# A change to a kernel

A Trainium2 kernel in Tile. Each change is traced through the code before it is run; then its result is given, and at the end why.

## The inputs

From the reference program:

~~~python
D_MODEL = 1024
BATCH = 1
SEQ = 2048
DEPTH = 2
N_MIXERS = 2
N_ATTN_LAYERS = (DEPTH + 1) // 2
N_POOL_LAYERS = DEPTH // 2
N_HEADS = 16
QK_NOPE_DIM = 64
QK_ROPE_DIM = 32
V_HEAD_DIM = 64
Q_LORA_RANK = 256
KV_LORA_RANK = 128
ROPE_THETA = 10000.0
Q_BLOCK = 128
POOL_WINDOWS = (2, 4, 8, 16)
N_POOL_GROUPS = 4
POOL_GROUP_DIM = D_MODEL // N_POOL_GROUPS
N_EXPERT_GROUPS = 8
EXPERTS_PER_GROUP = 8
N_EXPERTS = N_EXPERT_GROUPS * EXPERTS_PER_GROUP
TOP_K_IN_GROUP = 2
D_EXPERT = 256
EXPERT_BLOCK = 128
DEEPNORM_ALPHA = (2 * DEPTH) ** 0.25
DEEPNORM_BETA = (8 * DEPTH) ** -0.25
LN_EPS = 1e-5
RMS_EPS = 1e-6
kernel_name = 'mla_pool_hier_moe_deepnorm'
_drawn_inputs = setup_inputs
def setup_inputs(seed: int = 0) -> dict:
    key = jax.random.key(seed)
    ks = jax.random.split(key, 24)
    f32 = jnp.float32
    nrm = lambda k, shape, s: jax.random.normal(k, shape, f32) * s
    LAT = Q_LORA_RANK + KV_LORA_RANK + QK_ROPE_DIM
    return {
        'x': jax.random.normal(ks[0], (BATCH, SEQ, D_MODEL), f32),
        'positions': (jnp.arange(SEQ, dtype=jnp.int32)[None, :]
                      + jax.random.randint(ks[1], (BATCH, 1), 0, 4096, dtype=jnp.int32)),
        'ln_g': 1.0 + nrm(ks[2], (DEPTH, 2, D_MODEL), 0.02),
        'ln_b': nrm(ks[3], (DEPTH, 2, D_MODEL), 0.02),
        'mla_w_in': nrm(ks[4], (N_ATTN_LAYERS, D_MODEL, LAT), D_MODEL ** -0.5),
        'mla_q_norm': 1.0 + nrm(ks[5], (N_ATTN_LAYERS, Q_LORA_RANK), 0.02),
        'mla_w_uq': nrm(ks[6], (N_ATTN_LAYERS, Q_LORA_RANK, N_HEADS * (QK_NOPE_DIM + QK_ROPE_DIM)), Q_LORA_RANK ** -0.5),
        'mla_kv_norm': 1.0 + nrm(ks[7], (N_ATTN_LAYERS, KV_LORA_RANK), 0.02),
        'mla_w_ukv': nrm(ks[8], (N_ATTN_LAYERS, KV_LORA_RANK, N_HEADS * (QK_NOPE_DIM + V_HEAD_DIM)), KV_LORA_RANK ** -0.5),
        'mla_w_o': nrm(ks[9], (N_ATTN_LAYERS, N_HEADS * V_HEAD_DIM, D_MODEL), (N_HEADS * V_HEAD_DIM) ** -0.5 * DEEPNORM_BETA),
        'pool_w': nrm(ks[10], (N_POOL_LAYERS, N_POOL_GROUPS, POOL_GROUP_DIM, POOL_GROUP_DIM), POOL_GROUP_DIM ** -0.5 * DEEPNORM_BETA),
        'pool_b': nrm(ks[11], (N_POOL_LAYERS, D_MODEL), 0.02),
        'pool_scale': 1.0 + nrm(ks[12], (N_POOL_LAYERS, D_MODEL), 0.1),
        'moe_w_grp': nrm(ks[13], (DEPTH, D_MODEL, N_EXPERT_GROUPS), D_MODEL ** -0.5),
        'moe_b_grp': nrm(ks[14], (DEPTH, N_EXPERT_GROUPS), 0.01),
        'moe_w_exp': nrm(ks[15], (DEPTH, D_MODEL, N_EXPERTS), D_MODEL ** -0.5),
        'moe_b_exp': nrm(ks[16], (DEPTH, N_EXPERTS), 0.01),
        'moe_w1': nrm(ks[17], (DEPTH, N_EXPERTS, D_MODEL, D_EXPERT), D_MODEL ** -0.5),
        'moe_w3': nrm(ks[18], (DEPTH, N_EXPERTS, D_MODEL, D_EXPERT), D_MODEL ** -0.5),
        'moe_w2': nrm(ks[19], (DEPTH, N_EXPERTS, D_EXPERT, D_MODEL), D_EXPERT ** -0.5 * DEEPNORM_BETA),
    }
def setup_inputs(seed=0):
    import zlib
    import numpy as np
    out = dict(_drawn_inputs(seed))
    spreads = {}
    factors = {'mla_q_norm': 8.0,
     'mla_kv_norm': 8.0,
     'pool_b': 3.723,
     'moe_b_grp': 7.327,
     'moe_b_exp': 26.989}
    for name, (base, spread) in spreads.items():
        noise = np.random.default_rng([zlib.crc32(name.encode()), seed]).standard_normal(out[name].shape)
        drawn = base * np.exp(spread * noise) if base else spread * noise
        out[name] = __import__('jax').numpy.asarray(drawn.astype(out[name].dtype))
    for name, factor in factors.items():
        out[name] = (out[name] * factor).astype(out[name].dtype)
    return out
~~~

## The kernel

This version passes the check below. Parts that the changes do not touch are left out, as marked.

~~~python
import math
from contextlib import ExitStack
import numpy as np
import concourse.bass as bass
import concourse.tile as tile
from concourse import mybir
F32 = mybir.dt.float32
F32R = mybir.dt.float32r
BF16 = mybir.dt.bfloat16
I32 = mybir.dt.int32
U32 = mybir.dt.uint32
AF = mybir.ActivationFunctionType
ALU = mybir.AluOpType
AX = mybir.AxisListType
PSUM = bass.MemoryType.PSUM
DRAM = bass.MemoryType.DRAM
P = 128
S = 2048
D = 1024
NT = S // P
# ... lines 21 to 40 left out
NG = 8
NJ = 8
F = 256
# ... lines 44 to 49 left out
QL = 256
# ... lines 51 to 53 left out
TB = 512
# ... lines 55 to 58 left out
LN_EPS = 1e-5
ALPHA = 4 ** 0.25
TWO_PI = 2 * math.pi
PI_LO = 3.1415925
def groups():
# ... lines 64 to 77 left out
    work = mid.pop(0)
    for i in range(len(big)):
        for part in (small, big, mid if i % 3 == 1 else []):
            if part:
                work = work + part.pop(0)
# ... lines 83 to 85 left out
GROUPS, WORK = groups()
G = len(GROUPS)
LINE = list(dict.fromkeys(p for g in WORK for p, _ in GROUPS[g]))
ENDS = [max(i for i, g in enumerate(WORK) if any(x == p for x, _ in GROUPS[g])) for p in LINE]
def block_runs():
# ... lines 91 to 98 left out
    for (_, j, q), run in found.items():
        ps, gs = [p for p, _ in run], [g for _, g in run]
# ... lines 101 to 106 left out
def make_consts(tc, pool):
    nc = tc.nc
    c = Consts()
    c.ident = pool.tile([P, P], F32, name="ident")
    nc.gpsimd.memset(c.ident, 1.0)
    nc.gpsimd.affine_select(c.ident, c.ident, pattern=[[-1, P]], compare_op=ALU.is_equal, fill=0.0,
                            base=0, channel_multiplier=1)
# ... lines 114 to 131 left out
    c.half = pool.tile([P, 2], F32, name="half")
# ... lines 133 to 138 left out
def run_slots(starts):
    starts = {k: list(v) for k, v in starts.items()}
    active = []
    slot = min(starts)
    while active or any(k >= slot for k in starts):
        active += starts.pop(slot, [])
        for g in list(active):
            try:
                next(g)
            except StopIteration:
                active.remove(g)
        slot += 1
# ... lines 151 to 161 left out
def rsqrt(nc, pool, v):
    e, n = nc.vector, v.shape[1]
    y = pool.tile([P, n], I32, name="rsq_y", bufs=4)
    e.tensor_scalar(y, v.bitcast(I32), -0.5, 1597463007.0, op0=ALU.mult, op1=ALU.add)
    yf = y.bitcast(F32)
    h = pool.tile([P, n], F32, name="rsq_h", bufs=4)
    e.tensor_scalar(h, v, -0.5, None, op0=ALU.mult)
    t = pool.tile([P, n], F32, name="rsq_t", bufs=4)
    for i in range(3):
        if n == 1:
            e.tensor_scalar(t, yf, yf, h, op0=ALU.mult, op1=ALU.mult)
        else:
            e.tensor_tensor(t, yf, yf, op=ALU.mult)
            e.tensor_tensor(t, t, h, op=ALU.mult)
        e.scalar_tensor_tensor(v if i == 2 else yf, t, 1.5, yf, op0=ALU.add, op1=ALU.mult)
# ... lines 177 to 221 left out
def projections(tc, c, I, QN, QR, K, KR, V, CS, after):
    nc = tc.nc
    with ExitStack() as ctx, ExitStack() as ctxa:
        pa = ctxa.enter_context(tc.tile_pool(name="pj0", bufs=2, reuse_waits="tile"))
        psa = ctxa.enter_context(tc.tile_pool(name="pj_ps0", bufs=2, space=PSUM, reuse_waits="tile"))
        p1 = ctx.enter_context(tc.tile_pool(name="pj1", bufs=1, side="right", reuse_waits="tile"))
        p2 = ctx.enter_context(tc.tile_pool(name="pj2", bufs=2, side="right", reuse_waits="tile"))
        ps = ctx.enter_context(tc.tile_pool(name="pj_ps", bufs=2, side="right", space=PSUM, reuse_waits="tile"))
        xr = {}
        def load_x(t):
            xr[t] = pa.tile([P, ND, 256], F32, name="xr")
            for j in range(2 if t == 0 else 1):
                sl = slice(j * P, (j + 1) * P) if t == 0 else slice(0, 256)
# ... lines 235 to 257 left out
        def latents(t):
            b, tt = divmod(t, TB // P)
            if t % 2 == 0 and t > 0:
                yield from load_x(t)
            yield from wait_stages(4)
# ... lines 263 to 275 left out
            sq = pa.tile([P, QL], F32, name="sq", bufs=1)
# ... lines 277 to 280 left out
            rs = pa.tile([P, 2], F32, name="rs")
# ... lines 282 to 299 left out
            sl = slice(tt * P, (tt + 1) * P)
            for i in range(3):
                nc.scalar.activation(cH[:, i, sl], pc[:, i, :], AF.Copy, scale=gq[:, i:i + 1])
            yield
            for i in range(3):
                nc.vector.scalar_tensor_tensor(cL[:, i, sl], pc[:, i, :], gq[:, i:i + 1], cH[:, i, sl].bitcast(F32),
                                               op0=ALU.mult, op1=ALU.subtract)
            nc.vector.tensor_copy(kr[:, sl], pc[:DR, 3, :])
        def proj(b, col, w, ks, c0):
            cH, cL, kr = cc[b]
            pt = ps.tile([P, TB], F32, name="pt", bufs=4)
            n = 0
            cs = slice(col * P, (col + 1) * P)
# ... lines 313 to 331 left out
        def key_rope(b, tb):
            ky = p2.tile([P, TB], F32, name="qy")
            yield from rope(ky[:DR], cc[b][2], DR, tb)
# ... lines 335 to 343 left out
        def query_rope(b, tb, i):
# ... lines 345 to 347 left out
            yield from rope(y, pt, P, tb)
            nc.sync.dma_start(QR[4 * i:4 * i + 4, :, tb].rearrange("h d t -> (h d) t"), y)
        def value(b, tb, tt):
            cH, cL, kr = cc[b]
            v = p2.tile([P, H * DV], F32, name="v")
            sl = slice(tt * P, (tt + 1) * P)
            pvs = []
            for j in range(2):
                pv = ps.tile([P, TB], F32, name="pt", bufs=4)
                pvs.append(pv)
                cs = slice(H * DN + j * TB, H * DN + (j + 1) * TB)
                for n, (a, w) in enumerate(((cH, wkv[0]), (cL, wkv[0]), (cH, wkv[1]))):
                    nc.tensor.matmul(pv, a[:, 2, sl], w[:, 0, cs], start=(n == 0), stop=(n == 2))
# ... lines 361 to 363 left out
            t0 = b * TB + tt * P
            nc.sync.dma_start(V[t0:t0 + P, :], v)
        def jobs(b):
            tb = slice(b * TB, (b + 1) * TB)
# ... lines 368 to 375 left out
        def at(slot, g):
            starts.setdefault(slot, []).append(g)
        at(0, load_x(0))
        at(0, wsplit(win, I["w_in"]))
        for t in range(4):
            at(4 + 4 * t, latents(t))
        at(ROPE_AT, rope_stages)
        at(10, wsplit(wkv, I["w_ukv"], nc.gpsimd))
        at(14, wsplit(wuq, I["w_uq"], nc.gpsimd))
        base = 4 + 4 * 3 + 17
        per = 27
        for b in range(NB):
            for i, j in enumerate(jobs(b)):
                at(base + b * per + i, j)
            if b + 1 < NB:
                for i in range(4):
                    at(base + b * per - 11 + 7 * i, latents(4 * b + 4 + i))
        def behind():
            ctxa.close()
            for i, _ in enumerate(after()):
                if i % 2:
                    yield
        at(base + 3 * per + LATE, behind())
        run_slots(starts)
class Router:
    def __init__(self, tc, c, pool, work, psum, psum1, w_grp, b_grp, w_exp, b_exp, tag):
        nc = tc.nc
        self.tc, self.nc, self.c = tc, nc, c
        self.work, self.psum = work, psum
# ... lines 405 to 412 left out
        self.exp_ = pool.tile([P, NT, 2], F32, name=f"rexp{tag}")
        self.pos = pool.tile([P, NT, 2], F32, name=f"rpos{tag}")
        self.val = pool.tile([P, NT, 2, 2], F32, name=f"rval{tag}")
        for k in range(2):
            nc.gpsimd.tensor_scalar(self.val[:, :, k, 0], c.tok1, 1.0, float(k * S), op0=ALU.mult, op1=ALU.add)
# ... lines 418 to 423 left out
    def tile(self, t, xT):
        nc, c, w = self.nc, self.c, self.work
# ... lines 426 to 443 left out
        nc.scalar.activation(ge, lg[:, 0:NG], AF.Exp, bias=ngm, accum_out=gs)
# ... lines 445 to 449 left out
        nc.vector.tensor_reduce(es, tmp, axis=AX.X, op=ALU.add)
# ... lines 451 to 460 left out
        ps = w.tile([P, 1], F32, name="ps", bufs=4)
        nc.scalar.activation(pe, em[:, 0:2], AF.Exp, bias=nem, accum_out=ps)
        den = w.tile([P, 1], F32, name="den", bufs=4)
        nc.vector.tensor_tensor(den, ps, gs, op=ALU.mult)
# ... lines 465 to 477 left out
        if t in (FIRST_ORDER_AT, ORDER_AT):
            twice = w.tile([P, 2, NE], BF16, name="oh", bufs=4)
            sums = self.ohsum.unsqueeze(1).broadcast_to([P, 2, NE])
            if t == ORDER_AT:
                nc.vector.tensor_tensor(twice, sums, self.mark.unsqueeze(1).broadcast_to([P, 2, NE]), op=ALU.add)
            else:
                nc.vector.tensor_copy(twice, sums)
# ... lines 485 to 487 left out
        for k in range(2):
            nc.vector.scalar_tensor_tensor(rk[:, k], oh[:, k], 1.0, pr, op0=ALU.mult, op1=ALU.mult, accum_out=self.pos[:, t, k:k + 1])
        yield
        for k in range(2):
# ... lines 492 to 496 left out
            nc.tensor.matmul(self.ptab, ov.rearrange("p v e -> p (v e)"), ohp, start=(t == 0 and k == 0),
                             stop=(t == NT - 1 and k == 1))
    def arrange(self, twice, last):
        nc, c, w = self.nc, self.c, self.work
# ... lines 501 to 510 left out
        nc.vector.tensor_reduce(rank, above, axis=AX.X, op=ALU.add)
        col = rank
        if last:
            col = w.tile([P, 1], F32, name="ecol", bufs=1)
            at = w.tile([P, 1], F32, name="late", bufs=1)
            nc.vector.tensor_scalar(at, rank, NPRE - 0.5, float(AT3 + NPRE), op0=ALU.is_lt, op1=ALU.mult)
            nc.vector.tensor_scalar(col, rank, AT3 + NPRE - 0.5, float(-NPRE), op0=ALU.is_lt, op1=ALU.mult)
            nc.vector.tensor_tensor(col, col, at, op=ALU.add)
            nc.vector.tensor_tensor(col, col, rank, op=ALU.add)
        perm = self.perm if last else w.tile([P, 2, NE], F32, name="ov", bufs=2)
        for v in range(2 if last else 1):
            nc.vector.tensor_scalar(perm[:, v, :], c.iota[:, 0:NE], col, c.half[:, v:v + 1], op0=ALU.is_equal, op1=ALU.mult)
# ... lines 523 to 537 left out
        nc.vector.tensor_scalar(diag, c.ident[0:NE, 0:NE], near[0:NE], None, op0=ALU.mult)
        pm = self.psum.tile([P, NG + NE], F32, name="plog")
        nc.tensor.matmul(pm[:, 0:NE], c.ones[0:NE], diag, start=True, stop=True)
        nc.vector.tensor_copy(self.mark, pm[:, 0:NE])
    def finish(self, pool, tag):
        nc, c, w = self.nc, self.c, self.work
        flat = w.tile([P, RANKS], F32, name="ohp", bufs=2)
        nc.vector.tensor_copy(flat, self.ptab)
        pf = self.psum.tile([P, 2, G], F32, name="plog")
# ... lines 547 to 549 left out
        val = w.tile([P, 2, G], F32, name="fval", bufs=1)
        nc.vector.tensor_copy(val, pf)
        self.isrc, self.idst = slot_rows(nc, w, pool, val[:, 0, :], G, tag)
        self.gate = pool.tile([P, G], F32, name=f"gate{tag}")
        nc.vector.tensor_copy(self.gate, val[:, 1, :])
def slot_rows(nc, w, pool, val, n, tag):
    if val.space != bass.MemoryType.SB:
# ... lines 557 to 564 left out
    nc.vector.tensor_scalar(hi, d, S - 0.5, float(-S), op0=ALU.is_gt, op1=ALU.mult)
# ... lines 566 to 570 left out
class Attention:
    def __init__(self, tc, c, QN, QR, K, KR, V, M, R, OT):
# ... lines 573 to 577 left out
        self.ctx = ExitStack()
        self.maxima_of_all = self.all_maxima()
    def pool(self, name, bufs, **kw):
        return self.ctx.enter_context(self.tc.tile_pool(name=name, bufs=bufs, reuse_waits="tile", **kw))
    def begin(self):
# ... lines 583 to 585 left out
        self.psm = self.pool("at_psm", 2, space=PSUM)
        self.maskb = p0.tile([P, P], F32, name="maskb")
        nc.gpsimd.memset(self.maskb, 0.0)
        nc.gpsimd.affine_select(self.maskb, self.maskb, pattern=[[-1, P]], compare_op=ALU.is_ge, fill=-1.0e30,
# ... lines 590 to 602 left out
    def new_keys(self, pool, *heads):
        for h in heads:
            self.kt[h] = pool.tile([DQ + 1, 2, S], F32R, name=f"k{h}")
            self.nc.gpsimd.memset(self.kt[h][DQ:DQ + 1, 0].bitcast(F32), 1.0)
    def load_pair(self, hp, b):
        nc = self.nc
        tb = slice(b * TB, (b + 1) * TB)
        self.loaded.add((hp, b))
        if b == 0:
            self.vs[hp] = self.pq.tile([P, NT, P], F32, name="vt")
# ... lines 613 to 622 left out
    def load_queries(self, hp, b):
        nc = self.nc
        tb = slice(b * TB, (b + 1) * TB)
# ... lines 626 to 630 left out
            split(nc, q[0:DQ, j, 0], q[0:DQ, j, 1], raw, nc.gpsimd)
    def maxima(self, hp, b):
        nc = self.nc
        assert (hp, b) in self.loaded
        q = self.qs[hp, b]
        mx = self.pq.tile([P, 2, 4, 4], F32, name="mx")
        if b < 3:
            nc.gpsimd.memset(mx, -3.0e38)
        for tt in range(4):
            for j in range(2):
                kh = self.kt[(2 * hp + j) % 4]
                for ch in range(b + 1):
                    n = TB if ch < b else (tt + 1) * P
                    pm = self.psm.tile([P, TB], F32, name="pm", bufs=2)
                    nm = max(n, 2 * P)
                    nc.tensor.matmul(pm[:, :nm], q[0:DQ, j, 0, tt * P:(tt + 1) * P],
                                     kh[0:DQ, 0, ch * TB:ch * TB + nm], start=True, stop=True)
                    if ch == b:
                        nc.vector.tensor_tensor(pm[:, n - P:n], pm[:, n - P:n], self.maskb, op=ALU.add)
                    nc.vector.tensor_reduce(mx[:, j, tt, ch:ch + 1], pm[:, :n], axis=AX.X, op=ALU.max)
                    yield
        mc = self.pq.tile([P, 2, 4], F32, name="mc")
        nc.vector.tensor_reduce(mc, mx, axis=AX.X, op=ALU.max)
        yield
        yield
        pt = self.psm.tile([P, TB], F32, name="pm", bufs=2)
        nc.tensor.transpose(pt[:8, :P], mc.rearrange("p j t -> p (j t)"), self.c.ident)
        mr = self.pq.tile([8, P], F32R, name="mr")
        nc.vector.tensor_scalar(mr, pt[:8, :P], -1.0, None, op0=ALU.mult)
        nc.sync.dma_start(self.M[hp, b], mr.bitcast(F32))
        self.ready.add((hp, b))
        for j in range(2):
            nc.sync.dma_start(q[DQ:DQ + 1, j, 0, :].bitcast(F32),
                              self.M[hp, b, 4 * j:4 * j + 4].rearrange("t p -> (t p)").unsqueeze(0))
    def all_maxima(self):
        for i, x in enumerate(self.order):
            if 0 < i + 1 < len(self.order) and self.order[i + 1] != (0, NB - 1):
                self.load_queries(*self.order[i + 1])
            yield from self.maxima(*x)
    def finish(self, hp, b, po, acc):
        nc = self.nc
        yield
        pl = self.ps.tile([P, TB], F32, name="sc", bufs=4)
# ... lines 674 to 682 left out
        else:
            nc.scalar.copy(rl, pl)
            nc.scalar.copy(o, po)
            sums, recs = self.R[hp, b, 0], self.R[hp, b, 1]
            nc.sync.dma_start(sums.rearrange("(j t) -> j t", j=2), rl[0:P:DV])
            yield
            r8 = self.p2.tile([P, 8], F32, name="r8")
            nc.sync.dma_start(r8, sums.rearrange("(p t) -> p t", p=P))
# ... lines 691 to 704 left out
    def scores(self, hp, b, k):
# ... lines 706 to 710 left out
        ks = slice(k * P, (k + 1) * P)
        pe = self.p2.tile([P, 2, TB], F32, name="pe", bufs=4) if k else self.p2.tile([P, 2, TB], F32, name="acc", bufs=3)
        for j in range(2):
            kk = self.kt[(2 * hp + j) % 4]
            sc = self.ps.tile([P, TB], F32, name="sc", bufs=4)
# ... lines 716 to 736 left out
    def run(self, wo):
# ... lines 738 to 741 left out
        self.pso = self.pool("at_pso", 2, space=PSUM)
        self.ps = self.pool("at_ps", 2, space=PSUM)
# ... lines 744 to 746 left out
        for i, (hp, b, k) in enumerate(steps):
# ... lines 748 to 754 left out
            while (hp, b) not in self.ready:
# ... lines 756 to 759 left out
            for g in list(active):
                if next(g, g) is g:
                    active.remove(g)
            pending.append((hp, b, k, pe, c0))
            if len(pending) > 2:
                for _ in range(2):
                    g = self.apply(*pending.pop(0))
                    if g:
                        active.append(g)
        while pending:
            g = self.apply(*pending.pop(0))
            if g:
                active.append(g)
# ... lines 773 to 775 left out
        self.ctx.close()
def normalize(nc, w, z, total):
    nm = w.tile([P, 1], F32, name="lnnm", bufs=4)
    if total.shape[1] == 2:
        nc.vector.tensor_scalar(nm, total[:, 0:1], total[:, 1:2], -1.0 / D, op0=ALU.add, op1=ALU.mult)
    else:
        nc.vector.tensor_scalar(nm, total, -1.0 / D, None, op0=ALU.mult)
    yield
    sq = w.tile([P, D], BF16, name="lnsq", bufs=1)
    rs = w.tile([P, 1], F32, name="lnrs", bufs=4)
    nc.scalar.activation(sq, z, AF.Square, bias=nm, accum_out=rs)
    yield
    nc.vector.tensor_scalar(rs, rs, 1.0 / D, LN_EPS, op0=ALU.mult, op1=ALU.add)
    rsqrt(nc, w, rs)
    nb = w.tile([P, 1], F32, name="lnnb", bufs=4)
    nc.vector.tensor_tensor(nb, nm, rs, op=ALU.mult)
    yield
    nc.scalar.activation(z, z, AF.Identity, bias=nb, scale=rs)
class Norm:
    def __init__(self, tc, pool, work, g, b, tag, queue=None, tiles=None):
        nc = tc.nc
        self.nc, self.work = nc, work
        queue = queue or nc.scalar
        self.g, self.b = tiles or (pool.tile([P, D], F32, name=f"ln{x}{tag}") for x in "gb")
        queue.dma_start(self.g, g.partition_broadcast(P))
        queue.dma_start(self.b, b.partition_broadcast(P))
    def __call__(self, dst, z, total, engine=None):
        nc = self.nc
        yield from normalize(nc, self.work, z, total)
        yield
        (engine or nc.gpsimd).tensor_tensor(z, z, self.g, op=ALU.mult)
        yield
        nc.vector.tensor_tensor(dst, z, self.b, op=ALU.add)
def transposed(nc, c, ps, work, x, out):
    xT = work.tile([P, ND, P], F32, name="rxT")
    out.append(xT)
    for half in range(2):
        pt = ps.tile([P, 4, P], F32, name="rpt", bufs=2)
        for j in range(4):
            k = half * 4 + j
            nc.tensor.transpose(pt[:, j, :], x[:, k * P:(k + 1) * P], c.ident)
        yield
        nc.scalar.copy(xT[:, half * 4:half * 4 + 4, :], pt)
class OutWeights:
    def __init__(self, tc, I, pool):
        self.nc, self.w_o = tc.nc, I["w_o"]
        self.parts = [self.pair(pool, k) for k in range(NWO)]
        self.first = pool.tile([P, 2, ND, P], F32R, name="ofirst")
    @staticmethod
    def pair(pool, k):
        return [pool.tile([P, D], F32R, name=f"wo{s}{k}") for s in "HL"]
# ... lines 827 to 832 left out
def output_projection(tc, c, I, wo, OT, X1, rt_pool, prefetch):
    nc = tc.nc
    with ExitStack() as ctx:
        p1 = ctx.enter_context(tc.tile_pool(name="op1", bufs=1, reuse_waits="tile"))
        ps = ctx.enter_context(tc.tile_pool(name="op_ps", bufs=2, space=PSUM, reuse_waits="tile"))
        ps1 = ctx.enter_context(tc.tile_pool(name="op_ps1", bufs=1, space=PSUM, reuse_waits="tile"))
        w = ctx.enter_context(tc.tile_pool(name="op2", bufs=2, reuse_waits="tile"))
        for k in range(NWO, ND):
            wo.parts.append(wo.pair(p1, k))
            wo.fill(k, w.tile([P, D], F32, name="z", bufs=4))
        rt = Router(tc, c, rt_pool, w, ps, ps1, I["w_grp"][0], I["b_grp"][0], I["w_exp"][0], I["b_exp"][0], "0")
        norm = Norm(tc, p1, w, I["ln_g"][0, 0], I["ln_b"][0, 0], "00")
        loads = []
        os = [wo.first, p1.tile([P, 2, ND, P], F32R, name="osecond")]
        def token_tile(t):
            sl = slice(t * P, (t + 1) * P)
            o = os[t % 2]
            if t:
                wo.load(o, OT, t)
            z = w.tile([P, D], F32, name="z", bufs=4)
            loads.append(nc.sync.dma_start(z, I["x"][sl, :]))
            total = w.tile([P, 2], F32, name="total", bufs=4)
            yield
            for half in range(2):
                pz = ps.tile([P, 512], F32, name="pz", bufs=3)
                hs = slice(half * 512, half * 512 + 512)
                n = 0
                for k in range(ND):
                    for a, b in ((0, 0), (1, 0), (0, 1)):
                        nc.tensor.matmul(pz, o[:, a, k, :], wo.parts[k][b][:, hs], start=(n == 0), stop=(n == 3 * ND - 1))
                        n += 1
                yield
                nc.vector.scalar_tensor_tensor(z[:, hs], z[:, hs], ALPHA, pz, op0=ALU.mult, op1=ALU.add,
                                               accum_out=total[:, half:half + 1])
            yield from norm(z, z, total, nc.vector if t == NT - 1 else None)
            nc.scalar.dma_start(X1[sl, :], z)
            yield
            xT = []
            yield from transposed(nc, c, ps1, w, z, xT)
            yield
            yield from rt.tile(t, lambda k: xT[0][:, k, :])
        starts = tile_slots(token_tile, WO_AHEAD)
        starts.setdefault(FETCH_AT, []).append(prefetch(lambda: rt, lambda: loads[-1]))
        run_slots(starts)
        rt.finish(rt_pool, "0")
    return rt
def residual(nc, w, X, Y, sl, out, loads, x=None, bufs=6, engine=None):
    t0 = sl.start
    ya = w.tile([P, D], F32, name="rya", bufs=bufs)
    nc.sync.dma_start(ya, Y[sl, :])
    yb = w.tile([P, D], F32, name="ryb")
    loads.append(nc.sync.dma_start(yb, Y[t0 + S:t0 + S + P, :]))
    if x is None:
        x = w.tile([P, D], F32, name="rx")
        nc.sync.dma_start(x, X[sl, :])
    yield
    (engine or nc.gpsimd).tensor_tensor(ya, ya, yb, op=ALU.add)
    yield
    total = w.tile([P, 1], F32, name="rtotal", bufs=4)
    nc.vector.scalar_tensor_tensor(ya, x, ALPHA, ya, op0=ALU.mult, op1=ALU.add, accum_out=total)
    out += [ya, total]
class PoolMixer:
    def __init__(self, tc, c, I, pool):
        self.tc, self.c, self.I = tc, c, I
        self.band = [pool.tile([P, 4, n], F32, name=f"band{i}") for i, n in enumerate((P, P, REACH))]
        self.pw = pool.tile([P, 4, 2, F], F32, name="pw")
        self.ag = pool.tile([P, D], F32, name="ag")
        self.gcol = pool.tile([P, ND], F32, name="gcol")
        self.cpair = pool.tile([P, D], F32R, name="cpair")
        self.csel = pool.tile([P, P], F32R, name="csel")
    def build(self, row, square):
        nc, c, I = self.tc.nc, self.c, self.I
        pw, ag, gcol, cpair = self.pw, self.ag, self.gcol, self.cpair
        nc.scalar.dma_start(pw, I["pool_w"].rearrange("g (k p) d -> p g k d", p=P))
        nc.scalar.dma_start(gcol, I["ln_g"][0, 1].rearrange("(k p) -> p k", p=P))
        nc.scalar.dma_start(ag, I["ln_g"][0, 1].partition_broadcast(P))
        for g, win in enumerate((2, 4, 8, 16)):
# ... lines 910 to 919 left out
            nc.vector.tensor_tensor(first, first, c.ident, op=ALU.subtract)
            nc.vector.scalar_tensor_tensor(same, same, 1.0 / win, c.ident, op0=ALU.mult, op1=ALU.subtract)
# ... lines 922 to 930 left out
        nc.vector.tensor_scalar(ag, ag, ALPHA, None, op0=ALU.mult)
# ... lines 932 to 939 left out
        nc.vector.scalar_tensor_tensor(const, lb, ALPHA, const, op0=ALU.mult, op1=ALU.add)
# ... lines 941 to 943 left out
        nc.vector.tensor_tensor(one[:, 0:1], c.ident[:, 0:1], c.ident[:, HP:HP + 1], op=ALU.add)
        nc.vector.tensor_copy(self.csel, one[:, 0:1].broadcast_to([P, P]))
def pool_layer(tc, c, I, mixer, X1, Y, X3, rt_pool, prefetch):
    nc = tc.nc
    with ExitStack() as ctx:
        p1 = ctx.enter_context(tc.tile_pool(name="pl1", bufs=1, reuse_waits="tile"))
        ps = ctx.enter_context(tc.tile_pool(name="pl_ps", bufs=2, space=PSUM, reuse_waits="tile"))
        ps1 = ctx.enter_context(tc.tile_pool(name="pl_ps1", bufs=1, space=PSUM, reuse_waits="tile"))
        w = ctx.enter_context(tc.tile_pool(name="pl2", bufs=2, reuse_waits="tile"))
        band, pw, ag, cpair, csel = mixer.band, mixer.pw, mixer.ag, mixer.cpair, mixer.csel
        x2s, loads = {}, []
        n2 = rt = None
        def token_tile(t):
            sl = slice(t * P, (t + 1) * P)
            z = []
            yield from residual(nc, w, X1, Y, sl, z, loads)
            x2, total = z
            x2s[t] = x2
            yield from normalize(nc, w, x2, total)
            yield
            r = w.tile([P, D], F32, name="pres", bufs=4)
            nc.gpsimd.tensor_tensor(r, x2, ag, op=ALU.mult)
            pp = w.tile([P, ND, P], F32, name="pooled")
            for half in range(2):
                pt = ps1.tile([P, 4, P], F32, name="rpt", bufs=2)
                for j in range(4):
                    k = half * 4 + j
                    ks = slice(k * P, (k + 1) * P)
                    nc.tensor.matmul(pt[:, j, :], x2[:, ks], band[0 if t == 0 else 1][:, k // 2, :],
                                     start=True, stop=t == 0)
                    if t > 0:
                        nc.tensor.matmul(pt[:, j, 0:REACH], x2s[t - 1][:, ks], band[2][:, k // 2, :], start=False, stop=True)
                yield
                nc.scalar.copy(pp[:, half * 4:half * 4 + 4, :], pt)
            total = w.tile([P, 2], F32, name="ptotal", bufs=4)
            yield
            for half in range(2):
                hs = slice(half * 512, half * 512 + 512)
                pz = ps.tile([P, 2, F], F32, name="pz")
                nc.tensor.matmul(pz, csel, cpair[:, hs], start=True, stop=False)
                for i in range(2):
                    g = 2 * half + i
                    for k in range(2):
                        nc.tensor.matmul(pz[:, i, :], pp[:, 2 * g + k, :], pw[:, g, k, :], start=False, stop=(i == 1 and k == 1))
                yield
                nc.vector.scalar_tensor_tensor(r[:, hs], pz.rearrange("p a b -> p (a b)"), 1.0, r[:, hs],
                                               op0=ALU.mult, op1=ALU.add, accum_out=total[:, half:half + 1])
            yield from n2(r, r, total, nc.vector if t == NT - 1 else None)
            nc.scalar.dma_start(X3[sl, :], r)
            yield
            xT = []
            yield from transposed(nc, c, ps1, w, r, xT)
            yield
            yield from rt.tile(t, lambda k: xT[0][:, k, :])
        def setup():
            nonlocal n2, rt
            with tc.issue_after(loads[-1].ins):
                n2 = Norm(tc, p1, w, I["ln_g"][1, 0], I["ln_b"][1, 0], "10")
            rt = Router(tc, c, rt_pool, w, ps, ps1, I["w_grp"][1], I["b_grp"][1], I["w_exp"][1], I["b_exp"][1], "1")
            yield
        starts = tile_slots(token_tile, MIX_AHEAD)
        starts[3].append(setup())
        starts.setdefault(FETCH_AT, []).append(prefetch(lambda: rt, lambda: loads[-1]))
        run_slots(starts)
        rt.finish(rt_pool, "1")
    return rt
class Moe:
    def __init__(self, tc, c, X, Y, w1, w3, w2, wpool, tag):
        self.tc, self.nc, self.c = tc, tc.nc, c
        self.X, self.Y = X, Y
# ... lines 1014 to 1025 left out
    def load_down(self, e, pool):
        w2 = pool.tile([P, NF, D], F32, name="w2")
        self.loaded = self.nc.sync.dma_start(w2.rearrange("p k d -> p (k d)"), self.w2[e].rearrange("(p k) d -> p (k d)", p=P))
        return w2
    def spare(self, name):
        t = self.wpool.tile([P, 2, ND, F] if name == "w13" else [P, NF, D], F32, name=name)
        t = t.rearrange("p a b c -> p (a b c)" if name == "w13" else "p a b -> p (a b)")
        return [t[:, i:i + D] for i in range(0, t.shape[1], D)]
    def gather(self, xg, idx):
        self.last["Pool"] = self.nc.gpsimd.indirect_dma_start(
            out=xg, out_offset=None, in_=self.X, in_offset=bass.IndirectOffsetOnAxis(ap=idx, axis=0),
            bounds_check=S - 1, oob_is_err=False)
        return xg
    def scatter(self, y, idx):
        st = self.nc.gpsimd.indirect_dma_start(
            out=self.Y, out_offset=bass.IndirectOffsetOnAxis(ap=idx, axis=0), in_=y, in_offset=None,
            bounds_check=2 * S - 1, oob_is_err=False)
        for s in self.scat:
            self.tc.declare_no_dep(st.ins, s.ins, reason="every row of the result is written once")
        self.scat.append(st)
    def load_line(self, i):
        while len(self.up_w) < NE or len(self.down_w) < NE:
            nu, nd = len(self.up_w), len(self.down_w)
            room = {x: n < NE and (n < b or ENDS[n - b] < done) for x, n, b, done in
                    (("up", nu, self.nup, i), ("down", nd, self.ndown, i - 1))}
# ... lines 1051 to 1055 left out
            if kind == "up":
                self.up_w[p] = self.load_up(e, self.wpool if nu % self.nup < NW else self.extra)
            else:
                self.down_w[p] = self.load_down(e, self.wpool if nd % self.ndown < NW else self.extra)
    def turn(self, xg):
# ... lines 1061 to 1063 left out
        for half in range(2):
            pt = self.psum.tile([P, 4, P], F32, name="pt", bufs=2)
            for j in range(4):
                nc.tensor.transpose(pt[:, j, :], x[:, half * 4 + j, :], self.c.ident)
            (nc.vector.tensor_copy if half else nc.scalar.copy)(xT[:, half * 4:half * 4 + 4], pt)
        return xT
    def up(self, xT, ws, gate):
# ... lines 1071 to 1073 left out
        for k in range(ND):
            for j, w in enumerate(ws):
                js = slice(j * n, (j + 1) * n)
# ... lines 1077 to 1082 left out
    def turn_h(self, h):
# ... lines 1084 to 1086 left out
        for k in range(NF):
            nc.tensor.transpose(pt[:, k, :], x[:, k, :], self.c.ident)
# ... lines 1089 to 1091 left out
    def down(self, hT, ws):
        nc = self.nc
        y = self.pool.tile([P, D], F32, name="y", bufs=3)
        n = P // len(ws)
        for half in range(2):
            hs = slice(half * 512, half * 512 + 512)
            py = self.psum.tile([P, 512], F32, name="py", bufs=2)
            for k in range(NF):
                for j, w in enumerate(ws):
                    js = slice(j * n, (j + 1) * n)
                    nc.tensor.matmul(py[js], hT[:, k, js], w[:, k, hs], start=(k == 0), stop=(k == NF - 1), tile_position=(0, j * n))
            (nc.vector.tensor_copy if half else nc.scalar.copy)(y[:, hs], py)
        return y
    def prefetch(self, rt, last):
        while rt() is None or not rt().known:
            yield
        first = (NE - NPRE) // 2
        for i in range(NW):
            with self.tc.issue_after(last().ins):
                e = self.number(rt().first[0:1, first + i:first + i + 1])
                self.up_w[LINE[i]] = self.load_up(e, self.wpool)
                self.down_w[LINE[i]] = self.load_down(e, self.wpool)
            yield from wait_stages(3)
    def main(self, rt, pool, psum, extra, nup, ndown, at, aside):
        self.r, self.pool, self.psum = rt, pool, psum
        self.extra, self.nup, self.ndown = extra, nup, ndown
        nc, r = self.nc, rt
        self.xg = [pool.tile([P, D], F32, name=f"xg{i}", bufs=1) for i in range(3)]
        for t in self.xg:
            nc.gpsimd.memset(t, 0.0)
        def gather(i):
            if i < G:
# ... lines 1124 to 1128 left out
        for i in range(G + 1):
            if i < G:
# ... lines 1131 to 1140 left out
            if i + 1 < G:
                xT = self.turn(self.xg[(i + 1) % 3])
            if i < G:
                hT = self.turn_h(h)
            if i >= at:
                aside = aside() if i == at else aside
                with ExitStack() as behind:
                    for x in self.last.values():
                        behind.enter_context(self.tc.issue_after(x.ins))
                    next(aside, None)
    def counts(self):
# ... lines 1152 to 1170 left out
        thr = col("thr", S // P)
        nc.vector.tensor_scalar(thr, c.iota[:NE, 0:S // P], float(P), lim, op0=ALU.mult, op1=ALU.add)
        cmp = col("cmp", S // P)
        nc.vector.tensor_scalar(cmp, thr, cnt[:, 0:1], None, op0=ALU.is_lt)
        ov = col("ov1")
        nc.vector.tensor_reduce(ov, cmp, axis=AX.X, op=ALU.add)
# ... lines 1177 to 1181 left out
        member, after = col("member", NE), col("after", NE)
        nc.vector.tensor_scalar(member, c.iota[:NE, 0:NE], cum[:, 0:1], None, op0=ALU.is_ge)
        nc.vector.tensor_scalar(after, c.iota[:NE, 0:NE], cum[:, 1:2], None, op0=ALU.is_ge)
        nc.vector.tensor_tensor(member, member, after, op=ALU.subtract)
# ... lines 1186 to 1203 left out
        self.total = pool.tile([1, 1], I32, name="total", bufs=1)
        nc.vector.tensor_copy(self.total, pb[0:1, 0, 3 * NE:3 * NE + 1])
        self.jt = pool.tile([P, 1], F32, name="jt", bufs=1)
        nc.vector.memset(self.jt, 0.0)
    def table(self, expert, first, tag):
        nc, c, r, pool = self.nc, self.c, self.r, self.pool
        sel = pool.tile([P, NT * 2], F32, name="sel", bufs=1)
        nc.vector.tensor_scalar(sel, r.exp_.rearrange("p t k -> p (t k)"), expert, None, op0=ALU.is_equal)
        vs = pool.tile([P, NT * 2, 2], F32, name="vs", bufs=1)
        nc.vector.tensor_tensor(vs, r.val.rearrange("p t k v -> p (t k) v"),
                                sel.unsqueeze(2).broadcast_to([P, NT * 2, 2]), op=ALU.mult)
        pr = pool.tile([P, NT * 2], F32, name="prl", bufs=1)
        nc.vector.tensor_scalar(pr, r.pos.rearrange("p t k -> p (t k)"), first, None, op0=ALU.subtract)
        pt = self.psum.tile([P, NF, P], F32, name="pt2", bufs=1)
        for i in range(NT * 2):
            oh = pool.tile([P, P], F32, name="ohv", bufs=2)
            nc.vector.tensor_scalar(oh, c.iota[:, 0:P], pr[:, i:i + 1], None, op0=ALU.is_equal)
            nc.tensor.matmul(pt[:, 0, 0:2], oh, vs[:, i, :], start=(i == 0), stop=(i == NT * 2 - 1))
# ... lines 1222 to 1224 left out
    def overflow(self):
        nc, tc, c, pool = self.nc, self.tc, self.c, self.pool
        why = "4096 choices leave fewer than 64 blocks without a slot, 69 tokens or more to each"
        n = nc.values_load(self.total, min_val=0, max_val=NE, skip_runtime_bounds_check_because=why)
        with tc.For_i(0, n):
            self.scat = []
            joh = pool.tile([P, NE], F32, name="joh", bufs=1)
            nc.vector.tensor_scalar(joh, c.iota[:, 0:NE], self.jt, None, op0=ALU.is_equal)
            jm = pool.tile([P, 2, NE], F32, name="jm", bufs=1)
            nc.vector.tensor_tensor(jm, self.bl, joh.unsqueeze(1).broadcast_to([P, 2, NE]), op=ALU.mult)
            eb = pool.tile([P, 2], F32, name="eb", bufs=1)
            nc.vector.tensor_reduce(eb, jm, axis=AX.X, op=ALU.add)
            nc.vector.tensor_scalar(self.jt, self.jt, 1.0, None, op0=ALU.add)
            ei = pool.tile([1, 1], I32, name="eit", bufs=1)
            nc.vector.tensor_copy(ei, eb[0:1, 0:1])
            e = self.number(ei)
            w13, w2 = self.load_up(e, self.wpool), self.load_down(e, self.wpool)
            g, isrc, idst = self.table(eb[:, 0:1], eb[:, 1:2], "")
            hT = self.turn_h(self.up(self.turn(self.gather(self.xg[0], isrc)), [w13], g))
            self.scatter(self.down(hT, [w2]), idst)
def program(tc, I, out):
    nc = tc.nc
    with ExitStack() as ctx:
        dp = ctx.enter_context(tc.tile_pool(name="dram", bufs=1, space=DRAM))
        cp = ctx.enter_context(tc.tile_pool(name="consts", bufs=1, reuse_waits="tile"))
        X1 = dp.tile([S, D], F32, name="X1")
        X3 = dp.tile([S, D], F32, name="X3")
        Y = [dp.tile([2 * S, D], F32, name=f"Y{i}") for i in range(2)]
        QN = dp.tile([H, DN, S], F32, name="QN")
        QR = dp.tile([H, DR, S], F32, name="QR")
        K = dp.tile([H, DN, S], F32, name="K")
        KR = dp.tile([DR, S], F32, name="KR")
        CS = dp.tile([4, DR // 2, S], F32, name="CS")
        V = dp.tile([S, H * DV], F32, name="V")
        M = dp.tile([H // 2, NB, 8, P], F32, name="M")
        R = dp.tile([H // 2, NB, 2, 2 * TB], F32, name="R")
        OT = dp.tile([2, H * DV, S], F32, name="OT")
        c = make_consts(tc, cp)
        rp = ctx.enter_context(tc.tile_pool(name="rt", bufs=1, reuse_waits="tile"))
        attn = Attention(tc, c, QN, QR, K, KR, V, M, R, OT)
        projections(tc, c, I, QN, QR, K, KR, V, CS, attn.begin)
        wos = ctx.enter_context(ExitStack())
        wo = OutWeights(tc, I, wos.enter_context(tc.tile_pool(name="wo", bufs=1, side="right", reuse_waits="tile")))
        attn.run(wo)
        wp = ctx.enter_context(tc.tile_pool(name="wp", bufs=3, reuse_waits="tile"))
        moe = [Moe(tc, c, X, Y[i], I["w1"][i], I["w3"][i], I["w2"][i], wp, str(i)) for i, X in enumerate((X1, X3))]
        def experts(i, rt, nup, ndown, at, aside):
            with tc.tile_pool(name="mp", bufs=2, reuse_waits="tile") as mp, tc.tile_pool(name="mps", bufs=2, space=PSUM, reuse_waits="tile") as mps:
                with ExitStack() as ex:
                    xu = ex.enter_context(tc.tile_pool(name="wx", bufs=nup - NW, side="right", reuse_waits="tile"))
                    stages = lambda: aside(lambda: mp.tile([P, D], F32, name="y", bufs=3), lambda: mp.tile([P, P], F32, name="ohv", bufs=2))
                    moe[i].main(rt, mp, mps, xu, nup, ndown, at, stages)
                moe[i].overflow()
        rt = output_projection(tc, c, I, wo, OT, X1, rp, moe[0].prefetch)
        wos.close()
        with ExitStack() as mix:
            pool = mix.enter_context(tc.tile_pool(name="mix", bufs=1, side="right", reuse_waits="tile"))
            mixer = PoolMixer(tc, c, I, pool)
            experts(0, rt, 5, 5, MIX_AT, mixer.build)
            rt = pool_layer(tc, c, I, mixer, X1, Y[0], X3, rp, moe[1].prefetch)
        norms, xs = [], []
        def ending(row, square):
            with tc.issue_after(moe[1].loaded.ins):
                gb = moe[1].spare("w2")
                norms.append(Norm(tc, None, None, I["ln_g"][1, 1], I["ln_b"][1, 1], "11", nc.sync, gb))
                for name in ("w13", "w13", "w2"):
                    for x in moe[1].spare(name):
                        nc.sync.dma_start(x, X3[len(xs) * P:(len(xs) + 1) * P, :])
                        xs.append(x)
            yield
        experts(1, rt, 6, 6, G, ending)
        with tc.tile_pool(name="fin2", bufs=6, reuse_waits="tile") as w:
            norm = norms[0]
            norm.work = w
            def token_tile(t):
                sl = slice(t * P, (t + 1) * P)
                z = []
                yield from residual(nc, w, X3, Y[1], sl, z, [], xs[t] if t < len(xs) else None, 8, nc.vector if t % 2 else None)
                o = w.tile([P, D], F32, name="fo")
                yield from norm(o, *z)
                nc.scalar.dma_start(out[sl, :], o)
            run_slots({t: [token_tile(t)] for t in range(NT)})
def kernel(**inputs):
    import concourse.bacc as bacc
    from concourse.bass_utils import run_bass_kernel_spmd
    a = {k: np.asarray(v) for k, v in inputs.items()}
    w_in = a["mla_w_in"][0]
    w_uq = a["mla_w_uq"][0].reshape(QL, H, DQ)
    w_ukv = a["mla_w_ukv"][0].reshape(KL, H, DN + DV)
    rot = w_uq[:, :, DN:]
    freq = np.power(np.float32(10000.0), -np.arange(0, DR, 2, dtype=np.float32) / np.float32(DR))
    arrays = {
        "xT": a["x"][0].T,
        "x": a["x"][0],
        "positions": np.tile(a["positions"][0].reshape(-1, S * DR // 2 // P), (DR // 2, 1)),
        "invf": np.repeat(freq, P // (DR // 2))[:, None],
        "w_in": w_in,
        "w_uq": np.concatenate([w_uq[:, :, :DN].reshape(QL, -1), rot.reshape(QL, -1)], axis=1),
        "w_ukv": np.concatenate([w_ukv[:, :, :DN].reshape(KL, -1), w_ukv[:, :, DN:].reshape(KL, -1)], axis=1),
        "q_norm": a["mla_q_norm"][0],
# ... lines 1325 to 1341 left out
    I = {k[3:-5]: nc.dram_tensor(k, v.shape, mybir.dt.from_np(v.dtype), kind="ExternalInput").ap()
         for k, v in arrays.items()}
    out = nc.dram_tensor("out_0_dram", (S, D), F32, kind="ExternalOutput").ap()
# ... lines 1345 to 1347 left out
    return r.results[0]["out_0_dram"].reshape(1, S, D)
~~~

## The check

Each version is built for the chip and then run in the instruction-level simulator with its race detector on. The run must end, and the outputs must be finite and agree with the reference within bounds. A version can fail by a data race, a semaphore race, a deadlock, NaN or inf, wrong values, a read of memory that it has not written, or a refusal by the build. The simulator fills memory that was never written with NaN and refuses most reads of bytes that still belong to an earlier tile. Tile gives a tile its slot at its first write; tiles of one tag take their slots in the order in which the code first writes them, while other ready work may be reordered; a deadlock over slots is found when the kernel is built.

## Change 1, to the kernel above

~~~diff
--- before.py
+++ after.py
@@ -646,8 +646,9 @@
                     nc.tensor.matmul(pm[:, :nm], q[0:DQ, j, 0, tt * P:(tt + 1) * P],
                                      kh[0:DQ, 0, ch * TB:ch * TB + nm], start=True, stop=True)
                     if ch == b:
-                        nc.vector.tensor_tensor(pm[:, n - P:n], pm[:, n - P:n], self.maskb, op=ALU.add)
-                    nc.vector.tensor_reduce(mx[:, j, tt, ch:ch + 1], pm[:, :n], axis=AX.X, op=ALU.max)
+                        nc.vector.tensor_tensor_reduce(pm[:, n - P:n], pm[:, n - P:n], self.maskb, 1.0, -3.0e38, op0=ALU.add, op1=ALU.max, accum_out=mx[:, j, tt, ch:ch + 1])
+                    else:
+                        nc.vector.tensor_reduce(mx[:, j, tt, ch:ch + 1], pm[:, :n], axis=AX.X, op=ALU.max)
                     yield
         mc = self.pq.tile([P, 2, 4], F32, name="mc")
         nc.vector.tensor_reduce(mc, mx, axis=AX.X, op=ALU.max)
~~~

### Trace

1. The diff has one hunk, in `Attention.maxima`.
 - In the `ch == b` arm, the `tensor_tensor` mask add is replaced by `tensor_tensor_reduce(pm[:, n - P:n], pm[:, n - P:n], self.maskb, 1.0, -3.0e38, op0=ALU.add, op1=ALU.max, accum_out=mx[:, j, tt, ch:ch + 1])`.
 - The `tensor_reduce` over `pm[:, :n]` moves under `else:`, so it runs only for `ch < b`.
 - Touched: PSUM tag `pm` (2 slots) and SBUF tiles `maskb` and `mx`. No new tile, tag or DMA.

2. Operands of the new instruction. `pm` is PSUM F32 and `maskb` is SBUF F32, both [128,128]; `accum_out` is one F32 column of SBUF. The Trainium skill allows VectorE at most one tensor input from PSUM, and requires 4-byte writes there; one PSUM input and an F32 output satisfy both. There is a single SBUF tensor input, so the two-SBUF-input hang rule does not apply. The builder's signature for this call is not printed; nothing printed shows a refusal.

3. Are the bytes written first? For `tt=0`, `n=128`, `nm=256`: the matmul writes columns 0..255 and the instruction reads 0..127. For `tt=3`, `n=512`, columns 384..511 are read and 0..511 were written. `maskb` is filled in `begin`. For b=0, `mx` columns 1..3 come from `memset(mx, -3.0e38)` and column 0 from the accumulator. For b=3 the columns 0..2 come from `tensor_reduce` and column 3 from the accumulator. Every read column has a writer.

4. Ordering. The matmul, the vector instruction and the slot reuse all go through tile accesses that Tile tracks, including the accumulator output as an operand of the call. The later `tensor_reduce(mc, mx, ...)` depends on `mx`. No manual wait was removed, and one vector reader of `pm` remains per trip. No race is seen.

5. What is reduced? Before, `pm[:, :n]` covered all n columns of the diagonal chunk. Now the range is `n - P:n`, always 128 columns.
 - b=0, tt=0: n=128, range 0..127. Same set of keys.
 - b=0, tt=1: n=256, range 128..255. Keys 0..127 are dropped.
 - b=0, tt=3: n=512, range 384..511. Keys 0..383 are dropped.
 - b=2, tt=1: chunks 0 and 1 are still reduced whole, but keys 1024..1151 are dropped.
 No other instruction covers the dropped columns: for b=0 the loop `for ch in range(b + 1)` has the single trip ch=0, which takes the new arm.

6. Does a wrong maximum matter? `mr` is the negated maximum, sent through `M` into `q[DQ:DQ + 1, j, 0, :]`; `new_keys` puts 1.0 in row DQ of the keys. The score matmul therefore has this value as its shift. Softmax is unchanged by any finite shift, so a merely lower maximum would be harmless. The question is whether the exponent overflows.

7. Worst rows. With `pattern=[[-1, P]]`, `is_ge` and fill -1.0e30, row r of the block keeps columns 0..r. For b=0, tt=1, r=0 (token 128), only key 128 survives, so the shift is the token's own score. Keys 0..127 are valid causally but excluded from the maximum.

8. Size of the scores. `setup_inputs` multiplies `mla_q_norm` and `mla_kv_norm` by 8. An RMS-normalised latent times 8, through `mla_w_uq` of scale QL^-0.5, gives query entries of standard deviation about 8; the nope key entries are likewise about 8. The nope dot product over 64 dimensions has deviation 64·√64 = 512; the rope part adds about 8·√32 = 45. Divided by √96 ≈ 9.8, scores have deviation about 52. The scaling lines are left out; without the division they would be larger.

9. Overflow test. The maximum of 128 such scores is near 2.6·52 ≈ 135, and the own score is near 0 with deviation 52. fp32 exp overflows past about 88.7. The shifted score exceeds this whenever the own score is below about 46, roughly four times in five. There are 16 heads, and many low r in tt=1, 2 and 3 of b=0 behave alike. An overflow somewhere is practically certain. No clamp is visible; the score body is partly left out.

10. Consequence. An infinite probability enters the row sum and the value product: the sum becomes inf and its reciprocal 0, while the value product holds inf or NaN. Inf times 0 is NaN, which passes into `OT` and the output projection.

11. Weighing. Operands, first writes and ordering close; the narrowed range in step 5 follows through to overflow in step 9. The inputs make it near certain on every schedule. A refusal of the new call is only an unseen possibility. The forecast is non-finite values in attention, met before any comparison of finite values.

Verdict before the run: it produces NaN or inf (chance of passing: 4 in 100).

### Result

The version produced NaN or inf.

~~~text
NonfiniteError: dt.float32@sc_2628_set:[[512, 128], [1, 512]]_acted has 66 nonfinite elements, 0.1007080078125%
~~~

## Trying a fix

Step 5 found the dropped columns, step 9 the overflow. The message's 66 nonfinite elements, 0.1007080078125% of the 128 by 512 `sc` tile, are likely such exponentials. The repair must restore columns 0 to n-P-1 to the maximum; a fifth `mx` column needs less space than a wider mask.

~~~diff
--- before.py
+++ after.py
@@ -634,7 +634,6 @@
         assert (hp, b) in self.loaded
         q = self.qs[hp, b]
-        mx = self.pq.tile([P, 2, 4, 4], F32, name="mx")
-        if b < 3:
-            nc.gpsimd.memset(mx, -3.0e38)
+        mx = self.pq.tile([P, 2, 4, 5], F32, name="mx")
+        nc.gpsimd.memset(mx, -3.0e38)
         for tt in range(4):
             for j in range(2):
@@ -647,4 +646,6 @@
                                      kh[0:DQ, 0, ch * TB:ch * TB + nm], start=True, stop=True)
                     if ch == b:
+                        if tt:
+                            nc.vector.tensor_reduce(mx[:, j, tt, ch + 1:ch + 2], pm[:, :n - P], axis=AX.X, op=ALU.max)
                         nc.vector.tensor_tensor_reduce(pm[:, n - P:n], pm[:, n - P:n], self.maskb, 1.0, -3.0e38, op0=ALU.add, op1=ALU.max, accum_out=mx[:, j, tt, ch:ch + 1])
                     else:
~~~

The diagonal block keeps the fused mask and maximum; for `tt > 0` the earlier columns fill column b + 1 of `mx`, at most 4. The unconditional memset covers every unused column, so `mc` sees the full causal maximum. `mx` grows from 128 to 160 bytes per partition and slot, so a full SBUF could refuse it. A different meaning of the fused call's scalars, hidden so far, is the other small risk. Chance of passing: 86 in 100.

The patched version passed the check.

The pass confirms that putting columns 0 to n-P-1 back into the maximum removes the nonfinite elements, and that the larger `mx` fits; the patched version was not run on a chip. The patch cures the fault. It gives up fusion in part: for `tt > 0` a separate `tensor_reduce` runs beside the fused call. That the elements are exponentials stays a guess at left-out lines. The two hunks were not run apart.

## Why change 1 failed

The deciding rule is arithmetic, applied to a shift that the printed code sends into the scores and to an exponential in left-out lines: a lower shift is harmless only while every shifted score stays below the exponential's overflow limit, and a maximum over all the causal keys ensures that. Before the change, the mask add wrote back into `pm` and one `tensor_reduce` over `pm[:, :n]` then covered masked and unmasked columns alike. A chip would be harmed too, since the shift itself is wrong; its exact output was not run.

The trace in hindsight. Step 5 decided it, and step 9 carried the narrowed range to overflow. Recounted, these hold: the dropped keys of step 5, 1024 to 1151 included; 64·√64 = 512; 512/9.8 is about 52; 2.6·52 is about 135; 135 − 88.7 is about 46. The failing run settles the doubt in step 2, because the build accepted the call, and nonfinite values did appear despite the unseen lines of step 9. The pass of the patched version bears out the range as the fault. Steps 8 and 9 rested on left-out scaling and exponential lines. Step 10 was not observed, because the failing run stopped at the `sc` activation.

To carry over. When an elementwise operation and a reduction are fused into one instruction, check that every column the separate reduction covered is still reduced, and if the reduction is a maximum that shifts an exponential, size the dropped scores from the input scales.
